# A change to a kernel

A Trainium2 kernel in raw Bass. Each change is traced through the code before it is run; then its result is given, and at the end why.

## The inputs

From the reference program:

~~~python
D_MODEL = 2048
BATCH = 1
SEQ = 256
DEPTH = 1
N_MIXERS = 4
HEAD_DIM = 128
N_HEADS = D_MODEL // HEAD_DIM
Q_BLOCK = 128
EPS = 1e-6
FOX_FGATE_BIAS = 2.0
MLA_Q_RANK = 512
MLA_KV_RANK = 512
MLA_NOPE = 128
MLA_ROPE = 64
MLA_V = 128
ROPE_THETA = 10000.0
SGU_CHUNK = 128
SGU_WIDTH = D_MODEL
SGU_GROUP_DIM = 128
SGU_GROUPS = SGU_WIDTH // SGU_GROUP_DIM
D_FF = 5632
CONV_WIDTH = 3
CHUNK = 64
HG_HEADS = 8
HG_DK = 128
HG_DV = 128
HG_WIDTH = HG_HEADS * HG_DV
AT_HEADS = 16
AT_DH = 64
AT_WIDTH = AT_HEADS * AT_DH
LEFT_CHUNKS = 8
BAND = (LEFT_CHUNKS + 1) * CHUNK
REL_CLIP = 256
N_REL = 2 * REL_CLIP + 1
D_FF_2 = 4 * D_MODEL
N_BRANCH = 2
D_IN = 4 * HG_WIDTH + 3 * AT_WIDTH + N_BRANCH * D_MODEL
SPLIT_POINTS = (HG_WIDTH, 2 * HG_WIDTH, 3 * HG_WIDTH, 4 * HG_WIDTH,
                4 * HG_WIDTH + AT_WIDTH, 4 * HG_WIDTH + 2 * AT_WIDTH, 4 * HG_WIDTH + 3 * AT_WIDTH)
_drawn_inputs = setup_inputs
def setup_inputs(seed=0):
    out = dict(first_inputs(seed))
    for name, value in second_inputs(seed + 1).items():
        if name != "x":
            out[name + "_2"] = value
    return out
def setup_inputs(seed=0):
    import zlib
    import numpy as np
    out = dict(_drawn_inputs(seed))
    spreads = {}
    factors = {'ffn_conv_b': 7.111,
     'hg_norm_w_2': 25.502,
     'rel_bias_2': 24.554,
     'norm_mix_w_2': 6.469,
     'norm_mlp_w_2': 16.437,
     'norm_final_w_2': 7.393}
    for name, (base, spread) in spreads.items():
        noise = np.random.default_rng([zlib.crc32(name.encode()), seed]).standard_normal(out[name].shape)
        drawn = base * np.exp(spread * noise) if base else spread * noise
        out[name] = __import__('jax').numpy.asarray(drawn.astype(out[name].dtype))
    for name, factor in factors.items():
        out[name] = (out[name] * factor).astype(out[name].dtype)
    return out
~~~

## The kernel

This version passes the check below. Parts that the changes do not touch are left out, as marked.

~~~python
from contextlib import ExitStack
import numpy as np
import concourse.bass as bass
from concourse import mybir
ALU = mybir.AluOpType
ACT = mybir.ActivationFunctionType
AX_X = mybir.AxisListType.X
F32 = mybir.dt.float32
F32R = mybir.dt.float32r
U8 = mybir.dt.uint8
P = 128
T = 256
TT = T // P
D = 2048
KT = D // P
EPS = 1e-6
BIG = 1e30
CW = 512
JT = CW // P
RING = 4
AHEAD = RING - 1
SLOT_K = 2
SPC = KT // SLOT_K
NCH = D // CW
FOX_H = 16
GROUPS = FOX_H // JT
D_FF = 5632
# ... lines 28 to 37 left out
C_ID, C_MIRROR, C_CAUSAL, C_BAND, C_SEL, C_AUG, C_END = 0, 128, 256, 512, 768, 784, 790
G_MIX, G_FFN, G_MIX2, G_MLP2, G_FQ, G_FK, G_LB, G_END = 0, 16, 32, 48, 64, 65, 66, 82
def constants():
# ... lines 41 to 48 left out
    rows = np.arange(P) // FOX_H
    for col, group, v in ((0, 0, 1), (1, 1, 1), (2, 2, 1), (2, 3, 1), (3, 2, 1), (4, 3, 1), (5, 0, -1), (5, 1, -1)):
# ... lines 51 to 61 left out
class Chain:
    def __init__(self, eng, sem):
        self.eng, self.sem, self.base, self.n = eng, sem, 0, 0
    def link(self, ins):
        ins.then_inc(self.sem, 1)
        self.n += 1
        self.eng.wait_ge(self.sem, self.base + self.n)
# ... lines 69 to 74 left out
def build_program(nc, a, out):
    with ExitStack() as ctx:
        def sb(name, shape, dt=F32):
            return ctx.enter_context(nc.sbuf_tensor(name, shape, dt))
        def sem(name):
            return ctx.enter_context(nc.semaphore(name))
        raw = sb("raw", [P, RING, SLOT_K * CW])
        w_hi = sb("w_hi", [P, RING, SLOT_K * CW], F32R)
        w_lo = sb("w_lo", [P, RING, SLOT_K * CW], F32R)
        A_hi, A_lo = sb("A_hi", [P, KT, T], F32R), sb("A_lo", [P, KT, T], F32R)
        B_hi, B_lo = sb("B_hi", [P, KT, T], F32R), sb("B_lo", [P, KT, T], F32R)
        C_hi, C_lo = sb("C_hi", [P, JT, T], F32R), sb("C_lo", [P, JT, T], F32R)
        resid = sb("resid", [P, TT, D])
        const = sb("const", [P, C_END])
        levels = sb("levels", [P, LEVELS, P], U8)
        gain = sb("gain", [P, G_END])
        conv = sb("conv", [P, 4, 2 * D_FF // P])
# ... lines 92 to 96 left out
        ident = const[:, C_ID:C_ID + P]
        def unit(k):
            return scratch[:, k, :]
# ... lines 100 to 105 left out
        fq_scale = small[:, 44:45]
# ... lines 107 to 111 left out
        lb_tmp = small[:, 74:98]
        f_bias = small[:, 98:114]
        mean_t = small[:, 130:138]
        wait_slot = small[:, 143:144]
        acc = ctx.enter_context(nc.psum_tensor("acc", [P, 8, CW], F32))
        BK = [(0, 1), (2, 3), (4, 5), (6, 7)]
        D1_BANKS = [BK[0], BK[1], BK[0], BK[3]]
        D2_BANKS, D2_LAST = [BK[1], BK[3], BK[0], BK[1]], [BK[0], BK[3], BK[1], BK[0]]
        turn_ps = acc[:, 4:6, :].rearrange("p b c -> p (b c)")
        pair3 = acc[:, 6:8, :].rearrange("p b c -> p (b c)")
        landed = [sem(f"landed{i}") for i in range(RING)]
# ... lines 123 to 128 stand in the diff
        product, gated_hi, squared, merge_read = sem("product"), sem("gated_hi"), sem("squared"), sem("merge_read")
        hg_gated = sem("hg_gated")
        out_sent, hg_gain_in, levels_made = sem("out_sent"), sem("hg_gain_in"), sem("levels_made")
        tabs_turned, tabs_kept, f_turned = sem("tabs_turned"), sem("tabs_kept"), sem("f_turned")
        f_hi, f_lo = sem("f_hi"), sem("f_lo")
        z1_half, z1_first = sem("z1_half"), sem("z1_first")
        turned, turn_act, turn_dve = sem("turned"), sem("turn_act"), sem("turn_dve")
        squares, sums, rstd_ready = sem("squares"), sem("sums"), sem("rstd_ready")
        z1_out, res1_out, up1_out, down1_out = sem("z1_out"), sem("res1_out"), sem("up1_out"), sem("down1_out")
        z2_out, merged_out, res2_out = sem("z2_out"), sem("merged_out"), sem("res2_out")
        up2_out, down2_out = sem("up2_out"), sem("down2_out")
        head_sums, head_rstd, head_normed = sem("head_sums"), sem("head_rstd"), sem("head_normed")
        f_log, log_f, cum_turned, cum_kept = (
            sem("f_log"), sem("log_f"), sem("cum_turned"), sem("cum_kept"))
        gates_row, qk_turned, qk_kept = sem("gates_row"), sem("qk_turned"), sem("qk_kept")
        scored, masked, exped, probs = sem("scored"), sem("masked"), sem("exped"), sem("probs")
        probs_turned, probs_kept, mixed = sem("probs_turned"), sem("probs_kept"), sem("mixed")
        mixed_hi, mixed_lo = sem("mixed_hi"), sem("mixed_lo")
        gate_sig, gated = sem("gate_sig"), sem("gated")
        zeroed, filled = sem("zeroed"), sem("filled")
        lv_ready, lv_done, lv_kept = sem("lv_ready"), sem("lv_done"), sem("lv_kept")
        hg_mixed, hg_square, hg_sums, hg_rstd, hg_normed = (
            sem("hg_mixed"), sem("hg_square"), sem("hg_sums"), sem("hg_rstd"), sem("hg_normed"))
        hg_sig, gate2_sig = sem("hg_sig"), sem("gate2_sig")
        final_ready, gained = [sem("final_ready0"), sem("final_ready1")], sem("gained")
        act_self, dve_self, pool_self = sem("act_self"), sem("dve_self"), sem("pool_self")
# ... lines 155 to 172 left out
        TN_X, TN_RES1, TN_FFN1, TN_DOWN1 = 0, 4, 8, 8 + 2 * FFN1
# ... lines 174 to 212 left out
                    if p == 2 * j + at[kind]]
        stage_q, stage_k = unit(0), unit(1)
        v_sb, sq_sb = unit(2), unit(3)
        qT, kT = unit(4)[:, 0:T], unit(4)[:, T:2 * T]
        cum_l, cum_t = unit(5)[:, 0:T], unit(5)[:, T:2 * T]
        logf = unit(5)[:, 2 * T:3 * T].rearrange("p (t c) -> p t c", t=TT)
        until = unit(5)[:, 3 * T:4 * T]
        fw_raw = unit(6)[:, 0:256]
        f_lin = unit(6)[0:FOX_H, 320:320 + T]
        f_logit, f_abs = unit(6)[:, 256:288], unit(6)[:, 288:320]
        fw_hi, fw_lo = (c[:, 0, :].rearrange("p (k n) -> p k n", k=KT) for c in (C_hi, C_lo))
# ... lines 224 to 229 stand in the diff
        q2T, k2T = unit(6)[:, 0:T], unit(6)[:, T:3 * T].rearrange("p (u t) -> p u t", u=2)
        h_q, h_k, run, rest = unit(4), unit(5), unit(6), unit(7)
        h_v, h_g = unit(8), unit(9)
        Z = [unit(10), unit(11)]
        near, far = unit(12), unit(13)[:, 0:CW]
        GATE_U = [8, 9, 10, 11, 12, 13, 14, 4]
        gain_out = scratch[:, 4:6, :].rearrange("p u c -> p (u c)")
        @block.sync
        def _(sp):
            x = a["x"].rearrange("b (t p) d -> p (b t) d", p=P)
            def load(R, p, w, row, col, wait=True):
                ring = p % RING
                if wait:
                    sp.wait_ge(w_lo_ready, RING * R + p - AHEAD)
                src = w[row:row + SLOT_K * P, bass.ds(col, CW)].rearrange("(k p) n -> p k n", p=P)
                sp.dma_start(raw[:, ring, :].rearrange("p (k n) -> p k n", k=SLOT_K), src).then_inc(landed[ring], 16)
            def fox_body(R, g, first=False):
# ... lines 247 to 256 stand in the diff
            for p, (c, k) in enumerate(OUT1):
                load(R2, p, a["wo1"], k * SLOT_K * P, c * CW)
            def ups1(R, i):
                for k in range(2):
                    for s in range(SPC):
                        load(R, k * SPC + s, a["up1"], s * SLOT_K * P, i * CW + k * D_FF)
            def downs(R, p0, w, i):
                for n in range(NCH):
                    for s in range(JT // SLOT_K):
                        rows = w[bass.ds(i * CW + s * SLOT_K * P, SLOT_K * P), n * CW:(n + 1) * CW]
                        p = p0 + n * (JT // SLOT_K) + s
                        sp.wait_ge(w_lo_ready, RING * R + p - AHEAD)
                        sp.dma_start(raw[:, p % RING, :].rearrange("p (k n) -> p k n", k=SLOT_K),
                                     rows.rearrange("(k p) n -> p k n", p=P)).then_inc(landed[p % RING], 16)
# ... lines 271 to 296 left out
            for k in range(2 * TT):
                t, v = k % 2, slice(k // 2 * D // 2, (k // 2 + 1) * D // 2)
                sp.wait_ge(final_ready[t], k // 2 + 1)
                sp.dma_start(o[:, t, v], resid[:, t, v]).then_inc(out_sent, 16)
            sp.wait_ge(out_sent, 2 * TT * 16)
        @block.tensor
        def _(pe):
            def gemm(R, p, hi, lo, kp, banks, first, last, late=None, half=None):
                pe.wait_ge(w_lo_ready, RING * R + p + 1)
                ring = p % RING
                for t in range(TT):
                    if late and t == 1:
                        pe.wait_ge(*late)
                    for kk in range(SLOT_K):
                        kt = kp * SLOT_K + kk
                        wh, wl = (w[:, ring, kk * CW:(kk + 1) * CW] for w in (w_hi, w_lo))
# ... lines 313 to 315 left out
                        m = pe.matmul(o, lo[:, kt, ts], wh, start=False, stop=last and kk == SLOT_K - 1)
                    if half and t == 0:
                        m.then_inc(half, 1)
                m.then_inc(slot_done, 1)
            def turn(src, n):
                pe.wait_ge(turn_act, n)
                pe.wait_ge(turn_dve, n)
                for j in range(JT):
                    for t in range(TT):
                        m = pe.transpose(turn_ps[:, j * T + t * P:j * T + (t + 1) * P], src(t, j), ident)
                m.then_inc(turned, 1)
            def halves(u):
# ... lines 328 to 347 stand in the diff
                    pe.wait_ge(f_lo, 1)
                    pe.wait_ge(tabs_kept, 1)
                    o = acc[0:FOX_H, 6, 0:T]
                    for kt in range(KT):
                        pe.matmul(o, fw_hi[:, kt, :], A_hi[:, kt, :], start=kt == 0, stop=False)
                        pe.matmul(o, fw_lo[:, kt, :], A_hi[:, kt, :], start=False, stop=False)
                        m = pe.matmul(o, fw_hi[:, kt, :], A_lo[:, kt, :], start=False, stop=kt == KT - 1)
                    m.then_inc(f_turned, 1)
                if p == 11:
                    pe.wait_ge(f_kept, 1)
                    for t in range(TT):
                        m = pe.transpose(acc[:, 6, T + t * FOX_H:T + (t + 1) * FOX_H], f_lin[:, t * P:(t + 1) * P],
# ... lines 360 to 363 left out
            def cumulate():
# ... lines 365 to 367 left out
                pe.matmul(acc[:, 7, P:T], logf[:, 1, :], until[:, 0:P], start=False, stop=True).then_inc(cum_turned, 1)
# ... lines 369 to 381 left out
            def fox_step(kind, g, j):
# ... lines 383 to 397 left out
                if kind == "mix":
# ... lines 399 to 403 left out
                    pe.matmul(acc[:, 5, P:T], v(1, j), pT[:, T:T + P], start=False, stop=True).then_inc(mixed, 1)
            def fox_pass(R, g, first=False):
                for p in range(3 * SPC):
                    if first:
                        first_steps(p)
                    else:
                        for kind, j in fox_steps(p):
                            fox_step(kind, g - 1, j)
                    c, s = divmod(p, SPC)
                    late = None
                    if s == 0 and c == 0 and not first:
                        pe.wait_ge(z1_first, 3 * g)
# ... lines 416 to 421 stand in the diff
            with pe.Fori(2, GROUPS) as g:
                fox_pass(R1 + F1 * g, g)
            for p, (c, k) in enumerate(OUT1):
                for kind, j in fox_steps(p, last=True):
                    fox_step(kind, GROUPS - 1, j)
                for m in range(NCH - 1):
                    if p == OUT1_END[m] + 2:
                        pe.wait_ge(res1_out, m + 1)
                        pe.wait_ge(mixed_lo, FOX_H)
                        turn(chunk_of_resid(m), TN_RES1 + m)
                late = None
# ... lines 433 to 438 left out
                if p == 0:
                    pe.wait_ge(mixed_lo, FOX_H - JT)
                if p == 12:
                    pe.wait_ge(mixed_lo, FOX_H)
                gemm(R2, p, B_hi, B_lo, k, BK[c % 2], k == 0, k == SPC - 1, late)
            def ups1(R, i, first=False):
                for p in range(2 * SPC):
                    c, s = divmod(p, SPC)
                    if first:
                        if p == 0:
                            pe.wait_ge(res1_out, 3)
                            pe.wait_ge(turn_dve, TN_RES1 + 3)
# ... lines 451 to 453 left out
                        if p == 6:
                            pe.wait_ge(turn_dve, TN_RES1 + 4)
# ... lines 456 to 492 left out
            def level(g, k):
# ... lines 494 to 498 left out
                elif k == 0:
                    pe.wait_ge(turn_dve, TN_HG + 3 * g + 2)
                    pe.wait_ge(turn_act, TN_HG + 3 * g + 2)
# ... lines 502 to 526 left out
            def at_step(kind, g, j):
                n = FOX_H + 8 * g + j
                pair = FOX_H + 4 * g + j // 2
                if kind == "turn_qk":
                    pe.wait_ge(z2_out, 8 + 6 * g + 2)
                    pe.wait_ge(qk_kept, pair)
                    pe.wait_ge(turn_dve, TN_HG + 6)
                    pe.wait_ge(turn_act, TN_HG + 6)
# ... lines 535 to 562 left out
            for p in range(Z2 * SPC):
# ... lines 564 to 583 left out
                if p == 0:
                    pe.wait_ge(down1_out, 4 * FFN1 - 1)
                    pe.wait_ge(turn_dve, TN_DOWN1 + 3)
                if p == 6:
                    pe.wait_ge(turn_dve, TN_DOWN1 + 4)
# ... lines 589 to 592 left out
            for p in range(NCH * SPC):
# ... lines 594 to 597 left out
                if p == 0:
                    pe.wait_ge(z2_out, Z2 - 1)
                    pe.wait_ge(turn_dve, TN_HG + 6)
                if p == H:
                    pe.wait_ge(z2_out, Z2)
                    pe.wait_ge(mixed_lo, FOX_H + AT_H // 2)
# ... lines 604 to 606 left out
            for p in range(NCH * SPC):
# ... lines 608 to 614 left out
                if p == 0:
                    pe.wait_ge(turn_dve, TN_MERGE + 3)
                if p == 6:
                    pe.wait_ge(turn_dve, TN_MERGE + 4)
# ... lines 619 to 624 left out
            def ups2(R, i, first=False):
                for p in range(SPC):
                    if first:
                        if p == 0:
                            pe.wait_ge(res2_out, 3)
                            pe.wait_ge(turn_dve, TN_RES2 + 3)
# ... lines 631 to 633 left out
                        if p == 6:
                            pe.wait_ge(turn_dve, TN_RES2 + 4)
# ... lines 636 to 656 left out
        def _(act):
            chain = Chain(act, act_self)
            def split(R, p):
                q = p + AHEAD
                act.wait_ge(landed[q % RING], 16 * (R + q // RING + 1))
                if not (isinstance(R, int) and R + q // RING == 0):
                    act.wait_ge(slot_done, RING * R + p)
                act.activation(w_hi[:, q % RING, :], raw[:, q % RING, :], ACT.Copy).then_inc(w_hi_ready, 1)
            def evacuate(dst, banks, scale, after, done, func=ACT.Copy, half=None, first=None):
                for t in range(TT):
                    if half and t == 0:
                        act.wait_ge(*half)
                    elif not half and t == 0 or half and t == 1:
                        act.wait_ge(slot_done, after)
# ... lines 671 to 673 left out
                m.then_inc(done, 1)
            def square(k, c):
                act.wait_ge(squares, NCH * k + c)
                for t in range(TT):
                    m = act.activation(junk[:, :], resid[:, t, c * CW:(c + 1) * CW], ACT.Square, scale=D ** -0.5,
                                       accum_out=ssq[:, t * NCH + c:t * NCH + c + 1])
                    if t < TT - 1:
                        chain.link(m)
                m.then_inc(squares, 1)
            def operand(n, hi, kt, g=None):
                act.wait_ge(turned, n + 1)
                if g is None:
                    m = act.activation(hi[:, kt:kt + JT, :].rearrange("p k t -> p (k t)"), turn_ps, ACT.Copy)
                else:
                    for j in range(JT):
                        m = act.activation(hi[:, kt + j, :], turn_ps[:, j * T:(j + 1) * T], ACT.Copy,
                                           scale=gain[:, g + kt + j:g + kt + j + 1])
                m.then_inc(turn_act, 1)
            def softmax(n, buf):
                act.wait_ge(masked, n + 1)
                for t in range(TT):
                    v = prob[:, buf, t * P:t * P + (t + 1) * P]
                    m = act.activation(v, v, ACT.Exp, scale=-1.0, bias=least[:, 2 * buf + t:2 * buf + t + 1],
                                       accum_out=psums[:, 2 * buf + t:2 * buf + t + 1])
                m.then_inc(exped, 1)
            def keep_probs(n):
                act.wait_ge(probs_turned, n + 1)
                act.wait_ge(mixed, n)
                act.activation(pT[:, :], acc[:, 7, 0:3 * P], ACT.Copy).then_inc(probs_kept, 1)
            def keep_mix(n, nth, dst):
# ... lines 704 to 736 stand in the diff
                    act.wait_ge(rstd_ready, 1)
                if p == 8:
                    act.wait_ge(lb_shift, 1)
                    act.activation(lb_tmp[:, 0:16], lb_tmp[:, 0:16], ACT.Exp).then_inc(lb_exp, 1)
                if p == 9:
                    act.wait_ge(f_turned, 1)
                    act.activation(f_lin, acc[0:FOX_H, 6, 0:T], ACT.Copy).then_inc(f_kept, 1)
                if p == 12:
                    act.wait_ge(f_z, 1)
                    chain.link(act.activation(f_abs, f_logit, ACT.Abs))
# ... lines 747 to 752 stand in the diff
                    act.dma_start(hg_gain[:, :], a["hg_gain"].partition_broadcast(P)).then_inc(hg_gain_in, 16)
            def fox_step(kind, g, j):
                n = JT * g + j
                if kind == "turn_qk":
                    act.wait_ge(qk_turned, n + 1)
                    act.wait_ge(scored, n)
                    act.activation(qT, acc[:, 4, 0:T], ACT.Copy, scale=fq_scale)
                    act.activation(kT, acc[:, 4, T:2 * T], ACT.Copy, scale=gain[:, G_FK:G_FK + 1]).then_inc(qk_kept, 1)
                if kind == "score":
                    softmax(n, j % 2)
                if kind == "turn_p":
# ... lines 764 to 792 left out
            def conv_tap(i, half, dst, n):
                act.wait_ge(turned, n + 1)
                for j in range(JT):
                    col = JT * i + j + half * (D_FF // P)
                    m = act.activation(dst[:, j * T:(j + 1) * T], turn_ps[:, j * T:(j + 1) * T], ACT.Identity,
                                       scale=conv[:, 2, bass.ds(col, 1)], bias=conv[:, 3, bass.ds(col, 1)])
                m.then_inc(turn_act, 1)
            def conv_value(i):
                conv_tap(i, 1, u_T, TN_FFN1 + 2 * i + 1)
            def gated_value(i, hi=C_hi):
                act.wait_ge(product, i + 1)
                act.activation(hi[:, 0:JT, :].rearrange("p k t -> p (k t)"), u_T, ACT.Copy).then_inc(gated_hi, 1)
            def ups1(R, i, first=False):
                for p in range(2 * SPC):
# ... lines 807 to 811 left out
                    if not first and p == 1:
                        act.wait_ge(slot_done, RING * R)
# ... lines 814 to 816 left out
                    if p == 10:
# ... lines 818 to 820 left out
                        act.wait_ge(turn_dve, TN_FFN1 + 2 * i + 1)
                        act.activation(s_T, g_T, ACT.Sigmoid).then_inc(gate_sig, 1)
                    if p % SPC == SPC - 1:
                        if not (first and p < SPC):
                            act.wait_ge(turned, TN_FFN1 + 2 * i + p // SPC)
# ... lines 826 to 846 left out
            def keep_z2(c):
                after = RING * R4 + SPC * (c + 1)
                banks = BK[c % 2]
                if c < 8:
                    g, k = divmod(c, 4)
                    if k == 0 and g:
                        act.wait_ge(turned, TN_HG + 1)
                    if k == 1 and g:
                        act.wait_ge(turned, TN_HG + 2)
# ... lines 856 to 860 left out
                    if k == 3:
                        act.wait_ge(turn_dve, TN_HG + 3 * g + 2)
                        act.wait_ge(z2_out, c + 1)
                        act.activation(unit(14), h_g, ACT.Sigmoid).then_inc(hg_sig, 1)
                elif 8 <= c < 11 or 14 <= c < 17:
                    g, k = divmod(c - 8, 6)
                    if k < 2:
                        act.wait_ge(*((qk_turned, FOX_H + 4) if g else (turned, TN_HG + 5)))
                        evacuate((stage_q, stage_k)[k], banks, rstd, after, z2_out)
                    else:
                        act.wait_ge(slot_done, after)
                        act.wait_ge(*((mixed, FOX_H + 8) if g else (zeroed, 1)))
# ... lines 873 to 878 left out
                else:
                    if c == 11:
                        act.wait_ge(turned, TN_HG + 6)
                        act.wait_ge(hg_normed, 2)
                    if c == 21:
                        act.wait_ge(scored, FOX_H + AT_H)
# ... lines 885 to 903 left out
            for p in range(Z2 * SPC):
# ... lines 905 to 910 left out
                if step:
                    g, kind, k = step
                    if kind in ("turn_q", "turn_f"):
                        f = kind == "turn_f"
                        act.wait_ge(turned, TN_HG + 3 * g + f + 1)
                        act.wait_ge(turn_dve, TN_HG + 3 * g + f)
# ... lines 917 to 919 left out
                        act.activation(unit(14), turn_ps, ACT.Sigmoid).then_inc(turn_act, 1)
                    if kind == "mix":
                        act.wait_ge(hg_mixed, g + 1)
                        act.wait_ge(hg_gated, g + 1)
                        act.activation(unit(14), pair3, ACT.Square, scale=P ** -0.5).then_inc(hg_square, 1)
# ... lines 925 to 949 left out
            def ups2(R, i, first=False):
                for p in range(SPC):
# ... lines 952 to 956 left out
                    if not first and p == 2:
                        act.wait_ge(slot_done, RING * R)
                        operand(TN_FFN2 + i - 1, C_hi, 0)
                if not first:
                    act.wait_ge(turned, TN_FFN2 + i)
# ... lines 962 to 981 left out
            for k in range(2):
                v = resid[:, 1, k * D // 2:(k + 1) * D // 2]
                act.activation(v, v, ACT.Copy, scale=rstd[:, 1:2]).then_inc(final_ready[1], 1)
        @block.vector
        def _(dve):
            chain = Chain(dve, dve_self)
            f32 = lambda ap: ap.bitcast(F32)
            def split(R, p):
                q = p + AHEAD
                dve.wait_ge(w_hi_ready, RING * R + q + 1)
                dve.tensor_tensor(w_lo[:, q % RING, :], raw[:, q % RING, :], f32(w_hi[:, q % RING, :]),
                                  ALU.subtract).then_inc(w_lo_ready, 1)
            def operand(n, hi, lo, kt, g=None):
                dve.wait_ge(turn_act, n + 1)
                if g is None:
                    m = dve.tensor_tensor(flat(lo[:, kt:kt + JT, :]), turn_ps, f32(flat(hi[:, kt:kt + JT, :])), ALU.subtract)
                else:
                    for j in range(JT):
                        m = dve.scalar_tensor_tensor(
                            out=lo[:, kt + j, :], in0=turn_ps[:, j * T:(j + 1) * T],
                            scalar=gain[:, g + kt + j:g + kt + j + 1], in1=f32(hi[:, kt + j, :]),
                            op0=ALU.mult, op1=ALU.subtract)
                m.then_inc(turn_dve, 1)
            def flat(v):
                return v.rearrange("p k t -> p (k t)")
            def sum_squares(k):
                dve.wait_ge(squares, NCH * (k + 1))
                dve.tensor_reduce(ssum, ssq.rearrange("p (t c) -> p t c", t=TT), AX_X, ALU.add).then_inc(sums, 1)
            def add_chunk(c, banks, after, done):
                dve.wait_ge(slot_done, after)
                v = resid[:, :, c * CW:(c + 1) * CW]
                dve.tensor_tensor(v, v, acc[:, banks[0]:banks[1] + 1, :], ALU.add).then_inc(done, 1)
            def heads_of(u):
                return u.rearrange("p (h d) -> p h d", d=P)
            def mask_scores(n, buf, mask):
                dve.wait_ge(scored, n + 1)
                dve.memset(wait_slot, 0.0)
                for t in range(TT):
                    v = slice(t * P, t * P + (t + 1) * P)
                    m = dve.tensor_tensor_reduce(
                        out=prob[:, buf, v], in0=acc[:, 6, v], in1=const[:, mask + (1 - t) * P:mask + 2 * P],
                        scale=1.0, scalar=3e38, op0=ALU.add, op1=ALU.min,
                        accum_out=least[:, 2 * buf + t:2 * buf + t + 1])
                m.then_inc(masked, 1)
                dve.wait_ge(exped, n + 1)
                chain.link(dve.reciprocal(precip[:, 2 * buf:2 * buf + 2], psums[:, 2 * buf:2 * buf + 2]))
                for t in range(TT):
                    v = prob[:, buf, t * P:t * P + (t + 1) * P]
                    m = dve.tensor_scalar(v, v, precip[:, 2 * buf + t:2 * buf + t + 1], None, ALU.mult)
                m.then_inc(probs, 1)
# ... lines 1032 to 1055 stand in the diff
                if p == 9:
                    dve.wait_ge(lb_exp, 1)
                    chain.link(dve.tensor_tensor(lb_tmp[:, 16:24], lb_tmp[:, 0:8], lb_tmp[:, 8:16], ALU.add))
                    chain.link(dve.reciprocal(lb_tmp[:, 16:24], lb_tmp[:, 16:24]))
                    chain.link(dve.tensor_tensor(lbnd, lb_tmp[:, 0:8], lb_tmp[:, 16:24], ALU.mult))
                    chain.link(dve.tensor_scalar(one_lb, lbnd, -1.0, 1.0, ALU.mult, ALU.add))
                if p == 11:
                    dve.wait_ge(f_in, 32)
                    dve.wait_ge(f_turned, 2)
                    dve.wait_ge(rstd_ready, 1)
                    for t in range(TT):
                        v = slice(t * FOX_H, (t + 1) * FOX_H)
                        m = dve.scalar_tensor_tensor(out=f_logit[:, v], in0=acc[:, 6, T:T + TT * FOX_H][:, v],
                                                     scalar=rstd[:, t:t + 1], in1=f_bias, op0=ALU.mult, op1=ALU.add)
                    m.then_inc(f_z, 1)
                if p == 13:
                    dve.wait_ge(f_log, 1)
                    for k in range(4):
                        m = dve.scalar_tensor_tensor(out=logf[:, :, k * FOX_H:(k + 1) * FOX_H],
                                                     in0=f_logit.rearrange("p (t h) -> p t h", t=TT), scalar=0.0,
                                                     in1=f_abs.rearrange("p (t h) -> p t h", t=TT),
# ... lines 1077 to 1082 stand in the diff
                    for k, v in enumerate((cum_l, cum_r)):
                        c = C_AUG + 3 * k
                        chain.link(dve.tensor_scalar(cum_t, f32(cum_hi), const[:, c:c + 1], const[:, c + 2:c + 3],
                                                     ALU.mult, ALU.add))
                        m = dve.scalar_tensor_tensor(out=v, in0=f32(cum_lo), scalar=const[:, c + 1:c + 2], in1=cum_t,
                                                     op0=ALU.mult, op1=ALU.add)
                        if k == 0:
                            chain.link(m)
                    m.then_inc(cum_kept, 1)
            def head_squares(u, nth):
                dve.wait_ge(z1_out, nth)
                chain.link(dve.scalar_tensor_tensor(out=sq_sb, in0=u, scalar=1.0 / P, in1=u,
                                                    op0=ALU.mult, op1=ALU.mult))
                dve.tensor_reduce(head_ss, heads_of(sq_sb), AX_X, ALU.add).then_inc(head_sums, 1)
            def head_norm(u, nth):
                dve.wait_ge(head_rstd, nth)
                dve.tensor_tensor(heads_of(u), heads_of(u), head_rs.unsqueeze(2).to_broadcast([P, 2 * JT, P]),
                                  ALU.mult).then_inc(head_normed, 1)
# ... lines 1101 to 1138 left out
            def conv_taps(i, half, dst, n):
                dve.wait_ge(turn_act, n + 1)
                for d in (1, 2):
                    for j in range(JT):
                        col = JT * i + j + half * (D_FF // P)
# ... lines 1144 to 1149 left out
                m.then_inc(turn_dve, 1)
            def value_steps(step, i, hi=C_hi, lo=C_lo):
# ... lines 1152 to 1155 left out
                if step == 2:
                    dve.wait_ge(gated_hi, i + 1)
                    dve.tensor_tensor(flat(lo[:, 0:JT, :]), u_T, f32(flat(hi[:, 0:JT, :])), ALU.subtract).then_inc(gated, 1)
            def gated_product(i):
                dve.wait_ge(turn_dve, TN_FFN1 + 2 * i + 2)
                dve.tensor_tensor(u_T, u_T, g_T, ALU.mult).then_inc(product, 1)
# ... lines 1162 to 1197 left out
            def make_level(g, k):
                h = 1 << (k - 1)
                z = blocks_of(Z[k % 2], h)
                q, kk, r, e = (blocks_of(u, h) for u in (h_q, h_k, run, rest))
# ... lines 1202 to 1204 left out
                dve.tensor_tensor(z[:, :, 1, :], q[:, :, 1, :], r[:, :, 1, :], ALU.mult).then_inc(lv_ready, 1)
# ... lines 1206 to 1211 left out
            def keep_level(g, k):
# ... lines 1213 to 1219 left out
                if k == LEVELS:
                    dve.tensor_copy(far, o[:, 0:CW]).then_inc(lv_kept, 1)
# ... lines 1222 to 1224 left out
            for p in range(Z2 * SPC):
                split(R4, p)
                if p == 1:
# ... lines 1228 to 1231 left out
                    dve.wait_ge(filled, 5)
                step = hg_step(p)
                if step:
                    g, kind, k = step
                    if kind == "turn_q":
                        dve.wait_ge(turn_act, TN_HG + 3 * g + 1)
                        if g:
                            dve.wait_ge(lv_done, LEVELS + 1)
                        dve.scalar_tensor_tensor(out=h_q, in0=turn_ps, scalar=float(P) ** -0.5, in1=unit(14),
                                                 op0=ALU.mult, op1=ALU.mult).then_inc(turn_dve, 1)
                    if kind == "turn_f":
                        dve.wait_ge(turn_act, TN_HG + 3 * g + 2)
# ... lines 1244 to 1249 left out
                        dve.tensor_scalar(h_k, run, -1.0, 1.0, ALU.mult, ALU.add).then_inc(turn_dve, 1)
# ... lines 1251 to 1257 left out
                    if kind == "mix":
                        dve.wait_ge(hg_square, g + 1)
                        dve.tensor_reduce(head_ss, heads_of(unit(14)), AX_X, ALU.add).then_inc(hg_sums, 1)
                for g, b in enumerate(HG_AT):
                    if p == b + 32:
# ... lines 1263 to 1266 left out
                        dve.tensor_tensor(Z[0], Z[0], h_g, ALU.mult).then_inc(hg_normed, 1)
                    if p == b + 34:
                        operand(TN_HG + 3 * g + 2, B_hi, B_lo, g * JT)
                    if p == 4 * SPC * (g + 1):
                        dve.wait_ge(hg_sig, g + 1)
                        chain.link(dve.tensor_tensor(h_g, h_g, unit(14), ALU.mult))
                        dve.tensor_tensor(heads_of(h_g), heads_of(h_g),
                                          hg_gain[:, :].unsqueeze(1).to_broadcast([P, 2 * JT, P]),
                                          ALU.mult).then_inc(hg_gated, 1)
# ... lines 1276 to 1282 left out
            for p in range(NCH * SPC):
# ... lines 1284 to 1287 left out
                if s % H == H - 1:
                    k = s // H
                    dve.wait_ge(gate2_sig, n + 1)
                    dve.wait_ge(slot_done, RING * R5 + p + 1)
                    if k == 0 and n:
                        dve.wait_ge(turned, TN_MERGE + n)
                    g3 = unit(GATE_U[n + NCH * k]).rearrange("p (t c) -> p t c", t=TT)
                    dve.tensor_tensor((stage_q, stage_k)[k].rearrange("p (t c) -> p t c", t=TT), g3,
                                      acc[:, 2 * k:2 * k + 2, :], ALU.mult).then_inc(merge_read, 1)
# ... lines 1297 to 1308 left out
            def ups2(R, i, first=False):
# ... lines 1310 to 1317 left out
                dve.tensor_tensor(stage_q, stage_q, stage_q, ALU.mult).then_inc(squared, 1)
# ... lines 1319 to 1326 left out
            def gain_chunk(c):
                dve.wait_ge(squares, NCH * 4 + c + 1)
                v = slice(c * CW, (c + 1) * CW)
                dve.tensor_tensor(resid[:, :, v], resid[:, :, v], gain_out[:, v].unsqueeze(1).to_broadcast([P, TT, CW]),
                                  ALU.mult).then_inc(gained, 1)
# ... lines 1332 to 1339 left out
            for k in range(2):
                v = resid[:, 0, k * D // 2:(k + 1) * D // 2]
                dve.tensor_scalar(v, v, rstd[:, 0:1], None, ALU.mult).then_inc(final_ready[0], 1)
        @block.gpsimd
        def _(pool):
            chain = Chain(pool, pool_self)
            pool.memset(nothalf, -0.5).then_inc(filled, 1)
            pool.memset(eps, EPS).then_inc(filled, 1)
# ... lines 1348 to 1408 left out
def kernel(**inputs):
# ... lines 1410 to 1413 left out
    const, until, levels = constants()
# ... lines 1415 to 1425 left out
        "rows": np.concatenate([gains, taps, row_tiles("ffn_conv_b", 88)]),
# ... lines 1427 to 1438 left out
~~~

## The check

Each version is built for the chip and then run in the instruction-level simulator with its race detector on. The run must end, and the outputs must be finite and agree with the reference within bounds. A version can fail by a data race, a semaphore race, a deadlock, NaN or inf, wrong values, a read of memory that it has not written, or a refusal by the build. The simulator fills memory that was never written with NaN and refuses most reads of bytes that still belong to an earlier tile.

## Change 1, to the kernel above

~~~diff
--- before.py
+++ after.py
@@ -123,6 +123,9 @@
         w_hi_ready, w_lo_ready, slot_done = sem("w_hi_ready"), sem("w_lo_ready"), sem("slot_done")
         x_in = [sem(f"x_in{c}") for c in range(NCH)]
         ident_in, const_in, tab_in, f_kept = sem("ident_in"), sem("const_in"), sem("tab_in"), sem("f_kept")
+        x_early, w_early, mix_in, mix_turned = sem("x_early"), sem("w_early"), sem("mix_in"), sem("mix_turned")
+        early_turned, early_hi, early_lo = sem("early_turned"), sem("early_hi"), sem("early_lo")
+        w0_hi, w0_lo = sem("w0_hi"), sem("w0_lo")
         f_in, late_in, level_in, gain_in = sem("f_in"), sem("late_in"), sem("level_in"), sem("gain_in")
         bias_in = [sem("bias_in0"), sem("bias_in1")]
         lb_shift, lb_exp, f_z = sem("lb_shift"), sem("lb_exp"), sem("f_z")
@@ -224,6 +227,7 @@
         row_l, cum_r, cum_hi, cum_lo = C_hi[:, 1:3, :], C_hi[:, 3, :], C_lo[:, 1, :], C_lo[:, 2, :]
         prob = unit(7)[:, 0:768].rearrange("p (b c) -> p b c", b=2)
         tabs = unit(8)[:, 0:5 * P].rearrange("p (k c) -> p k c", k=5)
+        mix_rows = unit(8)[0:KT, 5 * P:6 * P]
         g_T, u_T, s_T = unit(1), unit(2), unit(3)
         v_pad = scratch[:, 2:4, :].rearrange("p t (h d) -> p t h d", d=P)
         bias_T = scratch[:, 4:6, :].rearrange("p u c -> p (u c)").rearrange("p (h t) -> p h t", t=T)
@@ -247,10 +251,21 @@
                 for k in range(3):
                     for s in range(SPC):
                         p = k * SPC + s
+                        if first and p == 0:
+                            first_loads()
+                            continue
                         if first and p < NCH:
+                            load(R, p, a["w1"], s * SLOT_K * P, g * CW + k * D, wait=False)
                             c = slice(p * CW, (p + 1) * CW)
                             sp.dma_start(resid[:, :, c], x[:, :, c]).then_inc(x_in[p], 16)
-                        load(R, p, a["w1"], s * SLOT_K * P, g * CW + k * D, wait=not (first and p < RING))
+                            continue
+                        load(R, p, a["w1"], s * SLOT_K * P, g * CW + k * D)
+            def first_loads():
+                h = CW // 2
+                sp.dma_start(resid[:, :, 0:h], x[:, :, 0:h]).then_inc(x_early, 16)
+                sp.dma_start(raw[:, 0, 0:CW], a["w1"][0:P, 0:CW]).then_inc(w_early, 16)
+                sp.dma_start(raw[:, 0, CW:2 * CW], a["w1"][P:2 * P, 0:CW]).then_inc(landed[0], 16)
+                sp.dma_start(resid[:, :, h:CW], x[:, :, h:CW]).then_inc(x_in[0], 16)
             fox_body(R1, 0, first=True)
             with sp.Fori(1, GROUPS) as g:
                 fox_body(R1 + F1 * g, g)
@@ -328,20 +343,49 @@
                 return lambda t, j: u[:, t * CW + j * P:t * CW + (j + 1) * P]
             def chunk_of_resid(c):
                 return lambda t, j: resid[:, t, c * CW + j * P:c * CW + (j + 1) * P]
+            def turn_pair(j0, done):
+                for j in (j0, j0 + 1):
+                    for t in range(TT):
+                        m = pe.transpose(turn_ps[:, j * T + t * P:j * T + (t + 1) * P], chunk_of_resid(0)(t, j), ident)
+                m.then_inc(done, 1)
+            def turn_tabs():
+                pe.wait_ge(tab_in, 16)
+                for k, (rows, col) in enumerate([(G_END, 0)] + [(88, P * (1 + k)) for k in range(4)]):
+                    m = pe.transpose(acc[:, 6 + k // 4, (col % CW):(col % CW) + rows], tabs[0:rows, k, :],
+                                     ident[0:rows, 0:rows])
+                m.then_inc(tabs_turned, 1)
+            def gemm_first():
+                for kk in range(SLOT_K):
+                    pe.wait_ge(early_hi, kk + 1)
+                    pe.wait_ge((w0_hi, w_hi_ready)[kk], 1)
+                    wh, wl = (w[:, 0, kk * CW:(kk + 1) * CW] for w in (w_hi, w_lo))
+                    for t in range(TT):
+                        pe.matmul(acc[:, BK[0][t], :], A_hi[:, kk, t * P:(t + 1) * P], wh, start=kk == 0, stop=False)
+                    pe.wait_ge(early_lo, kk + 1)
+                    for t in range(TT):
+                        pe.matmul(acc[:, BK[0][t], :], A_lo[:, kk, t * P:(t + 1) * P], wh, start=False, stop=False)
+                    pe.wait_ge((w0_lo, w_lo_ready)[kk], 1)
+                    for t in range(TT):
+                        m = pe.matmul(acc[:, BK[0][t], :], A_hi[:, kk, t * P:(t + 1) * P], wl, start=False, stop=False)
+                m.then_inc(slot_done, 1)
             pe.wait_ge(ident_in, 16)
-            pe.wait_ge(tab_in, 16)
-            for k, (rows, col) in enumerate([(G_END, 0)] + [(88, P * (1 + k)) for k in range(4)]):
-                m = pe.transpose(acc[:, 6 + k // 4, (col % CW):(col % CW) + rows], tabs[0:rows, k, :],
-                                 ident[0:rows, 0:rows])
-            m.then_inc(tabs_turned, 1)
+            pe.wait_ge(mix_in, 16)
+            pe.transpose(acc[:, 7, P:P + KT], mix_rows, ident[0:KT, 0:KT]).then_inc(mix_turned, 1)
             def first_steps(p):
                 if p == 0:
+                    pe.wait_ge(x_early, 16)
+                    turn_pair(0, early_turned)
                     pe.wait_ge(x_in[0], 16)
-                    turn(chunk_of_resid(0), TN_X)
-                if p < 6 and p % 2 == 0:
-                    c = p // 2 + 1
-                    pe.wait_ge(x_in[c], 16)
-                    turn(chunk_of_resid(c), TN_X + c)
+                    turn_pair(2, turned)
+                if p == 1:
+                    pe.wait_ge(turn_dve, TN_X + 1)
+                if p in (1, 2, 3):
+                    pe.wait_ge(x_in[p], 16)
+                    turn(chunk_of_resid(p), TN_X + p)
+                if p in (2, 4):
+                    pe.wait_ge(turn_dve, TN_X + 1 + p // 2)
+                if p == 4:
+                    turn_tabs()
                 if p == 6:
                     pe.wait_ge(turn_dve, NCH)
                 if p == 9:
@@ -416,6 +460,9 @@
                         late = z1_out, 3 * g
                     if s == 0 and c == 2:
                         pe.wait_ge(z1_out, 3 * g + 1)
+                    if first and p == 0:
+                        gemm_first()
+                        continue
                     gemm(R, p, A_hi, A_lo, s, BK[c % 2], s == 0, s == SPC - 1, late, z1_half if s == SPC - 1 else None)
             fox_pass(R1, 0, first=True)
             fox_pass(R1 + F1, 1)
@@ -704,33 +751,49 @@
                 act.wait_ge(mixed, n + 1)
                 act.activation(dst, acc[:, 5, 0:T].unsqueeze(1), ACT.Copy).then_inc(mixed_hi, 1)
             act.dma_start(ident, a["const"][:, C_ID:C_ID + P]).then_inc(ident_in, 16)
+            act.dma_start(mix_rows, a["rows"][0:KT, :]).then_inc(mix_in, 16)
+            act.wait_ge(mix_turned, 1)
+            chain.link(act.activation(gain[:, G_MIX:G_MIX + KT], acc[:, 7, P:P + KT], ACT.Copy))
+            def early_operand(j):
+                return act.activation(A_hi[:, j, :], turn_ps[:, j * T:(j + 1) * T], ACT.Copy,
+                                      scale=gain[:, G_MIX + j:G_MIX + j + 1])
+            def early_split(kk):
+                v = slice(kk * CW, (kk + 1) * CW)
+                return act.activation(w_hi[:, 0, v], raw[:, 0, v], ACT.Copy)
+            act.wait_ge(early_turned, 1)
+            early_operand(0).then_inc(early_hi, 1)
+            act.wait_ge(w_early, 16)
+            early_split(0).then_inc(w0_hi, 1)
+            early_operand(1).then_inc(early_hi, 1)
+            act.wait_ge(landed[0], 16)
+            early_split(1).then_inc(w_hi_ready, 1)
             act.dma_start(tabs[0:88, :, :], a["rows"].rearrange("(k r) c -> r k c", k=5)).then_inc(tab_in, 16)
-            act.dma_start(fw_raw.rearrange("p (k n) -> p k n", k=KT),
-                          a["w1"][:, 3 * D:3 * D + FOX_H].rearrange("(k p) n -> p k n", p=P)).then_inc(f_in, 16)
-            act.dma_start(f_bias, a["b_f"].partition_broadcast(P)).then_inc(f_in, 16)
-            act.dma_start(const[:, P:C_END], a["const"][:, P:C_END]).then_inc(const_in, 16)
-            act.wait_ge(tabs_turned, 1)
-            act.activation(gain[:, :], acc[:, 6, 0:G_END], ACT.Copy)
-            act.activation(conv[:, 0:3, :], acc[:, 6, P:4 * P].rearrange("p (k c) -> p k c", k=3)[:, :, 0:88], ACT.Copy)
-            chain.link(act.activation(conv[:, 3, :], acc[:, 7, 0:88], ACT.Copy))
-            act.activation(fq_scale, gain[:, G_FQ:G_FQ + 1], ACT.Copy, scale=-float(P) ** -0.5).then_inc(tabs_kept, 1)
-            split(0, -AHEAD)
-            operand(TN_X, A_hi, 0, G_MIX)
+            act.wait_ge(turned, 1)
+            early_operand(2).then_inc(early_hi, 1)
+            early_operand(3).then_inc(turn_act, 1)
             split(0, 1 - AHEAD)
             operand(TN_X + 1, A_hi, JT, G_MIX)
             split(0, 2 - AHEAD)
+            operand(TN_X + 2, A_hi, 2 * JT, G_MIX)
+            def keep_tabs():
+                act.wait_ge(tabs_turned, 1)
+                act.activation(gain[:, KT:G_END], acc[:, 6, KT:G_END], ACT.Copy)
+                act.activation(conv[:, 0:3, :], acc[:, 6, P:4 * P].rearrange("p (k c) -> p k c", k=3)[:, :, 0:88], ACT.Copy)
+                chain.link(act.activation(conv[:, 3, :], acc[:, 7, 0:88], ACT.Copy))
+                act.activation(fq_scale, gain[:, G_FQ:G_FQ + 1], ACT.Copy, scale=-float(P) ** -0.5).then_inc(tabs_kept, 1)
             def first_steps(p):
-                if p in (1, 3):
-                    c = 2 + p // 2
-                    operand(TN_X + c, A_hi, c * JT, G_MIX)
+                if p == 0:
+                    operand(TN_X + 3, A_hi, 3 * JT, G_MIX)
+                if p == 1:
+                    act.wait_ge(filled, 5)
+                if 1 <= p <= 4:
+                    square(0, p - 1)
                 if p == 2:
-                    act.wait_ge(filled, 5)
-                    square(0, 0)
+                    act.dma_start(f_bias, a["b_f"].partition_broadcast(P)).then_inc(f_in, 16)
+                    act.dma_start(fw_raw.rearrange("p (k n) -> p k n", k=KT),
+                                  a["w1"][:, 3 * D:3 * D + FOX_H].rearrange("(k p) n -> p k n", p=P)).then_inc(f_in, 16)
                 if p == 4:
-                    square(0, 1)
-                if p == 5:
-                    square(0, 2)
-                    square(0, 3)
+                    keep_tabs()
                 if p == 6:
                     act.wait_ge(f_in, 32)
                     act.activation(fw_hi[:, :, :].rearrange("p k n -> p (k n)"), fw_raw, ACT.Copy).then_inc(f_hi, 1)
@@ -747,6 +810,7 @@
                     chain.link(act.activation(f_abs, f_abs, ACT.Exp, scale=-1.0))
                     act.activation(f_abs, f_abs, ACT.Ln, bias=1.0).then_inc(f_log, 1)
                 if p == 7:
+                    act.dma_start(const[:, P:C_END], a["const"][:, P:C_END]).then_inc(const_in, 16)
                     act.dma_start(until, a["until"]).then_inc(late_in, 16)
                 if p == 14:
                     act.dma_start(unit(9), a["levels"]).then_inc(level_in, 16)
@@ -1032,24 +1096,37 @@
             def keep_mix(nth, hi, lo):
                 dve.wait_ge(mixed_hi, nth + 1)
                 dve.tensor_tensor(lo, acc[:, 5, 0:T].unsqueeze(1), f32(hi), ALU.subtract).then_inc(mixed_lo, 1)
-            split(0, -AHEAD)
-            operand(TN_X, A_hi, A_lo, 0, G_MIX)
+            def early_operand(j):
+                dve.wait_ge(*((early_hi, j + 1) if j < 3 else (turn_act, 1)))
+                return dve.scalar_tensor_tensor(
+                    out=A_lo[:, j, :], in0=turn_ps[:, j * T:(j + 1) * T], scalar=gain[:, G_MIX + j:G_MIX + j + 1],
+                    in1=f32(A_hi[:, j, :]), op0=ALU.mult, op1=ALU.subtract)
+            def early_split(kk):
+                v = slice(kk * CW, (kk + 1) * CW)
+                dve.wait_ge((w0_hi, w_hi_ready)[kk], 1)
+                return dve.tensor_tensor(w_lo[:, 0, v], raw[:, 0, v], f32(w_hi[:, 0, v]), ALU.subtract)
+            early_operand(0).then_inc(early_lo, 1)
+            early_split(0).then_inc(w0_lo, 1)
+            early_operand(1).then_inc(early_lo, 1)
+            early_split(1).then_inc(w_lo_ready, 1)
+            early_operand(2)
+            early_operand(3).then_inc(turn_dve, 1)
             split(0, 1 - AHEAD)
             operand(TN_X + 1, A_hi, A_lo, JT, G_MIX)
             split(0, 2 - AHEAD)
+            operand(TN_X + 2, A_hi, A_lo, 2 * JT, G_MIX)
             def first_steps(p):
-                if p in (1, 3):
-                    c = 2 + p // 2
-                    operand(TN_X + c, A_hi, A_lo, c * JT, G_MIX)
+                if p == 0:
+                    operand(TN_X + 3, A_hi, A_lo, 3 * JT, G_MIX)
                 if p == 5:
                     sum_squares(0)
                 if p == 6:
-                    dve.wait_ge(const_in, 16)
                     dve.wait_ge(f_hi, 1)
                     dve.tensor_tensor(flat(fw_lo[:, :, :]), fw_raw, f32(flat(fw_hi[:, :, :])),
                                       ALU.subtract).then_inc(f_lo, 1)
                 lb0, lb1 = gain[:, G_LB:G_LB + HG_H], gain[:, G_LB + HG_H:G_LB + 2 * HG_H]
                 if p == 7:
+                    dve.wait_ge(tabs_kept, 1)
                     chain.link(dve.tensor_tensor(lb_tmp[:, 16:24], lb0, lb1, ALU.max))
                     dve.tensor_tensor(lb_tmp[:, 0:8], lb0, lb_tmp[:, 16:24], ALU.subtract)
                     dve.tensor_tensor(lb_tmp[:, 8:16], lb1, lb_tmp[:, 16:24], ALU.subtract).then_inc(lb_shift, 1)
@@ -1077,6 +1154,7 @@
                                                      op0=ALU.min, op1=ALU.subtract)
                     m.then_inc(log_f, 1)
                 if p == 2 * SPC:
+                    dve.wait_ge(const_in, 16)
                     dve.wait_ge(cum_turned, 1)
                     chain.link(dve.tensor_copy(cum_hi, acc[:, 7, 0:T]))
                     chain.link(dve.tensor_tensor(cum_lo, acc[:, 7, 0:T], f32(cum_hi), ALU.subtract))
~~~

### Trace

1. The hunks in order.
 - Semaphores: nine new names, `x_early` to `w0_lo`.
 - `mix_rows`: `unit(8)[0:16, 640:768]`.
 - SP: `first_loads` splits x chunk 0 and weight slot 0 in halves; pieces 1 to 3 load without a wait.
 - PE: a 16-column transpose into bank 7, `turn_pair`, `turn_tabs` moved to p=4, `gemm_first` on banks 0 and 1, new `first_steps`.
 - ACT: early gain, operand and split; `keep_tabs` at p=4; DMAs moved to p=2 and p=7; squares at p=1..4.
 - DVE: early operand and split; `const_in` wait moved from p=6 to p=16; new `tabs_kept` wait at p=7.

2. Loads. `resid[:, :, 0:256]` signals `x_early`, and columns 256:512 signal `x_in[0]`. `turn_pair(0)` reads j=0,1, columns 0..255, after `x_early`; `turn_pair(2)` reads j=2,3 after `x_in[0]`. Raw slot 0 columns 0:512 signal `w_early`, and 512:1024 signal `landed[0]`. ACT waits for each before its half-split. `landed[0]` still gets 16 once for piece 0, so the next use of the slot still expects 32. Each split DMA has its own semaphore, so partial DMA counts cannot be mixed. `first_loads` is defined before `fox_body(R1, 0, first=True)` is called. This closes.

3. First gain. Are `gain[:, 0:16]` written before use? `mix_rows` holds rows 0..15, the G_MIX rows of the packed array. PE waits `ident_in` and `mix_in`, and writes `acc[:, 7, 128:144]`; input [16,128] and identity [16,16] give [128,16]. ACT waits `mix_turned`, copies, and `chain.link` waits for completion. DVE reads the gain only after `early_hi`, which ACT raises later. `tabs` ends at column 640 of unit 8 and `mix_rows` starts there, so the later table DMA does not overlap. Closed by the chain link.

4. The early operands. `turn_ps` is banks 4 and 5; j=0,1 occupy bank 4, j=2,3 occupy bank 5. `turn_pair(2)` may run while ACT reads bank 4, but it writes bank 5 only. ACT op 2 reads bank 5 after `turned` is 1. `turn(chunk_of_resid(1), 1)` rewrites both banks after `turn_act` 1 and `turn_dve` 1, raised by the last operand on each engine. No PE write meets a reader.

5. Can ACT and DVE read one bank together? ACT op 0 raises `early_hi` to 1; DVE op 0 then reads bank 4 columns 0..255, while ACT, after `early_split(0)`, reads bank 4 columns 256..511 in op 1. Nothing orders those two. Likewise ACT op 2 raises `early_hi` to 3, DVE op 2 reads bank 5, and ACT op 3 reads the other half of bank 5 with no wait between. The Trainium skill's PSUM page says that on hardware even ScalarE-read against VectorE-read in one bank and quadrant collides. The columns are disjoint and both accesses are reads, so no value depends on their order. Whether the simulator's detector flags two reads in a bank is not shown. This stays open as the main risk.

6. `gemm_first`. At kk=0: `early_hi` 1 and `w0_hi` 1 cover A_hi[0] and the first half of `w_hi`; `early_lo` 1 covers A_lo[0]; `w0_lo` 1 covers the first half of `w_lo`. At kk=1: `early_hi` 2, `w_hi_ready` 1, `early_lo` 2, `w_lo_ready` 1. Each bank, 0 for t=0 and 1 for t=1, gets `start` on its first matmul only, then five more accumulate. All three products are present. `slot_done` becomes 1, as a normal gemm would leave it, and piece 1 continues with start False.

7. Slot reuse. SP's load p=4 waits `w_lo_ready` ≥ 1, raised by `early_split(1)` on DVE. That instruction follows `early_split(0)` on a strict FIFO queue, and DVE had waited for ACT's splits. ACT's split of q=4 waits `slot_done` 1. No raw or split half is overwritten while read.

8. Operand counts. Gemm p uses kt 2p and 2p+1. p=1 needs kt 2,3: `turn_dve` 1. p=2 needs kt 4,5: `turn_dve` 2, waited after its turn. p=4 needs kt 8,9: wait is 1+4//2 = 3. p=6: 4. The waits match. `turned`, `turn_act` and `turn_dve` each end at 4, which equals `TN_RES1`.

9. Deadlock. PE p=1: turn 1, then gemm with `w_lo_ready` 2, from split q=1, which ACT and DVE place before operand 1. PE p=2: turn 2 needs operand 1; gemm needs split q=2, placed before operand 2. PE p=3: turn 3 needs operand 2; its gemm needs q=3, at p=0 of the loops. ACT's operand 3 needs `turned` 4, issued by PE before gemm 3, so either order of split and `first_steps` at p=0 proceeds. ACT p=4 needs `slot_done` 4 and then `tabs_turned`; PE reaches p=4 after gemm 3 with `turn_dve` 3, and the table DMA is already queued. No cycle.

10. Tables. `turn_tabs` writes bank 6 and bank 7 columns 0..87. ACT's only earlier bank 7 read precedes `early_hi`, on which PE waited. `keep_tabs` writes `gain[:, 16:82]`, disjoint from the columns DVE may be reading. PE waits `tabs_kept` before `f_lin` overwrites bank 6. DVE's lb0 and lb1 reads now wait `tabs_kept`. ACT's later `fq_scale` read follows `f_turned`, behind PE's `tabs_kept` wait. Closed.

11. Moved DMAs. `f_bias` and `fw_raw` go out at ACT p=2, and both readers wait `f_in` 32 or follow `f_hi`. `const[:, 128:]` is sent at ACT p=7. DVE's steps at p=6, 7, 9, 11 and 13 read no const column; its first const read is C_AUG at p=16, directly after the `const_in` wait. Masks come later on the same engine. PE's printed early transposes use `ident`, loaded separately. Pool's uses are in lines left out.

12. Squares. ACT reads resid chunks at p=1..4 after operand 3 saw `turned` 4, and PE had waited for every x DMA first. `filled` 5 is awaited at p=1, before them. `squares` reaches 4 after p=4, and DVE's `sum_squares` at p=5 waits for 4. No count is lost.

13. Weighing. Values, counts and ordering all close, and no cycle appears. The riskiest new access is the unordered ACT and DVE read pair in banks 4 and 5, from `early_operand`; it changes no bytes, but would be a bank conflict if reads are counted. For writes to those banks, `turn`'s waits on `turn_act` and `turn_dve` close the case. The forecast is a pass, with a bank conflict as the chief alternative.

Verdict before the run: it passes the check (chance of passing: 70 in 100).

### Result

The version failed with a data race.

~~~text
PsumBankConflict: PSUM bank conflict (core 0): DVE READ(acc) and the earlier Activation READ(acc) both use PSUM bank 4, partitions 0-31, and nothing orders them: the earlier instruction is Activation instruction #6 and engine DVE is only synchronized with Activation instructions through #4.
Prior Instruction I-8922 : ACT Activation out=[dt.float32r@A_hi_set+256:[[4096, 128], [1, 256]]] in=[dt.float32@acc_set+2304:[[4096, 128], [1, 256]], 0, dt.float32@gain_set+1:[[82, 128], [1, 1]], 0] func=ActivationFunctionType.Copy  update:S[early_hi]++1
Current Instruction I-11479 : DVE TensorScalarPtr wait:S[early_hi]>=1 out=[dt.float32r@A_lo_set:[[4096, 128], [1, 256]]] in=[dt.float32@acc_set+2048:[[4096, 128], [1, 256]], dt.float32@gain_set:[[82, 128], [1, 1]], dt.float32@A_hi_set:[[4096, 128], [1, 256]]] op0=AluOpType.mult reverse0=False op1=AluOpType.subtract reverse1=False apply_transpose=False is_tensor_scalar_addr=False is_scalar_tensor_tensor=True is_tensor_tensor_scan=False negate_second_output=False  update:S[early_lo]++1
~~~

## Trying a fix

Step 5 found it. Activation #6 is ACT `early_operand(1)`, raising `early_hi` to 2; DVE `early_operand(0)` waits only for 1, so both read bank 4 unordered. Operands 2 and 3 repeat this in bank 5. DVE must wait for ACT's last read of each bank.

~~~diff
--- before.py
+++ after.py
@@ -1098,5 +1098,5 @@
                 dve.tensor_tensor(lo, acc[:, 5, 0:T].unsqueeze(1), f32(hi), ALU.subtract).then_inc(mixed_lo, 1)
             def early_operand(j):
-                dve.wait_ge(*((early_hi, j + 1) if j < 3 else (turn_act, 1)))
+                dve.wait_ge(*((early_hi, 2) if j < 2 else (turn_act, 1)))
                 return dve.scalar_tensor_tensor(
                     out=A_lo[:, j, :], in0=turn_ps[:, j * T:(j + 1) * T], scalar=gain[:, G_MIX + j:G_MIX + j + 1],
~~~

`early_hi` 2 follows both ACT reads of bank 4, and `turn_act` 1 follows both of bank 5; ACT's next reads need a PE turn that waits for `turn_dve` 1. No ACT step up to these signals waits on DVE, so no cycle arises and no count changes. The remaining risk is a second fault hidden behind this early stop, such as a use of `const` in Pool's left-out lines. A pass is more likely. Chance of passing: 77 in 100.

The patched version passed the check.

The run confirms that waiting for `early_hi` 2 and `turn_act` 1 cures the conflict; the patched version was not run on a chip. The bank 5 half was read from the code and never tested alone. Given up: VectorE's slice 0 and `early_split(0)` now follow ScalarE's slice 1, and slice 2 follows slice 3. For bank 4, ScalarE's slice 1 could wait for `early_lo` 1 instead; bank 5 would need a signal of its own, and neither was run. The guessed fault in Pool's left-out lines did not appear.

## Why change 1 failed

Two engines may not touch one PSUM bank and quadrant at once, reads included: the check and the Trainium skill's PSUM page agree. Before the change, `operand` raised `turn_act` once, after all four slices, which kept VectorE off both banks until ScalarE had finished. On hardware overlapping reads put the results at risk: the page measured error 1004 and wrong data for ScalarE-read against VectorE-read.

The trace in hindsight. Step 5 found the pair and the page's warning, then set it aside: "The columns are disjoint and both accesses are reads, so no value depends on their order." That is false by the same page: disjoint columns still collide, and colliding readers mostly get wrong data. Step 13 repeats it as "it changes no bytes" and forecasts a pass, although it names a bank conflict as the chief alternative and the check fails a version by a data race, which is how the result reports this one. Its "Values, counts and ordering all close" is false too, since step 5 had found pairs that nothing orders.

The printed code was enough: the wait for `early_hi, j + 1` admits slice j while ScalarE goes on to slice j+1, and both slices of a pair lie in one 512-column bank.

Step 5's second pair, in bank 5, is a fault of the same kind that the message does not name; the patched version orders it with `turn_act` 1. Step 10 is wrong in a name: `f_lin` lies in SBUF, and what first overwrites bank 6 is the matmul into `o`, which does follow PE's `tabs_kept` wait. A recount of steps 6 and 8 holds: one start and five accumulating matmuls per bank, and `turn_dve` waits of 1, 2, 3 and 4.

To carry over. When one handoff over a PSUM tile is split into several signals, check that no two engines access the same bank and quadrant unordered; disjoint columns and read-only access do not make it safe.
